# A change to a kernel

A Trainium2 kernel in raw Bass. Each change is traced through the code before it is run; then its result is given, and at the end why.

## The inputs

From the reference program:

~~~python
D_MODEL = 1024
BATCH = 1
SEQ = 512
DEPTH = 1
DEC_BATCH = 8
DEC_SEQ = 4
PAST_LEN = 256
PAGE_SIZE = 128
PLE_DIM = 256
D_FF = 2816
GLA_HEADS = 4
GLA_DK = 64
GLA_DV = 128
GLA_RANK = 16
GLA_GATE_TEMP = 16.0
GLA_CHUNK = 64
SB_HEADS = 8
SB_DH = 64
SB_QBLOCK = 128
SB_BIAS_INIT = -8.0
EPS = 1e-6
GLA_QK_W = GLA_HEADS * GLA_DK
GLA_V_W = GLA_HEADS * GLA_DV
SB_W = SB_HEADS * SB_DH
MIX_WIDTH = GLA_V_W + SB_W
IN_SIZES = (GLA_QK_W, GLA_QK_W, GLA_V_W, GLA_V_W, GLA_RANK, SB_W, SB_W, SB_W)
IN_WIDTH = 2 * GLA_QK_W + 2 * GLA_V_W + GLA_RANK + 3 * SB_W
kernel_name = 'hymba_gla_stickbreak_macaron_decoder_step'
_drawn_inputs = setup_inputs
def setup_inputs(seed: int = 0) -> dict:
    key = jax.random.key(seed)
    ks = jax.random.split(key, 40)
    n_pages = PAST_LEN // PAGE_SIZE
    used = DEC_BATCH * n_pages
    n_pool = used + used // 4
    def nrm(k, shape, scale=1.0):
        return jax.random.normal(k, shape, jnp.float32) * scale
    def gain(k, n):
        return 1.0 + nrm(k, (DEPTH, n), 0.05)
    page_table = jax.random.permutation(ks[0], n_pool)[:used].reshape(DEC_BATCH, n_pages).astype(jnp.int32)
    return {
        'x_prompt': nrm(ks[1], (BATCH, SEQ, D_MODEL)),
        'x_sample': nrm(ks[2], (DEC_BATCH, DEC_SEQ, D_MODEL)),
        'cache_sb_k': nrm(ks[3], (DEPTH, n_pool, PAGE_SIZE, SB_HEADS, SB_DH)),
        'cache_sb_v': nrm(ks[4], (DEPTH, n_pool, PAGE_SIZE, SB_HEADS, SB_DH)),
        'state_gla': nrm(ks[5], (DEPTH, DEC_BATCH, GLA_HEADS, GLA_DK, GLA_DV)),
        'page_table': page_table,
        'p_prompt': nrm(ks[6], (DEPTH, BATCH, SEQ, PLE_DIM)),
        'p_sample': nrm(ks[7], (DEPTH, DEC_BATCH, DEC_SEQ, PLE_DIM)),
        'f1_pre': gain(ks[8], D_MODEL),
        'f1_in': nrm(ks[9], (DEPTH, D_MODEL, 2 * D_FF), D_MODEL ** -0.5),
        'f1_out': nrm(ks[10], (DEPTH, D_FF, D_MODEL), D_FF ** -0.5),
        'f1_post': gain(ks[11], D_MODEL),
        'mix_pre': gain(ks[12], D_MODEL),
        'w_in': nrm(ks[13], (DEPTH, D_MODEL, IN_WIDTH), D_MODEL ** -0.5),
        'gate_w': nrm(ks[14], (DEPTH, GLA_RANK, GLA_QK_W), GLA_RANK ** -0.5),
        'gate_b': nrm(ks[15], (DEPTH, GLA_QK_W), 0.1),
        'gla_norm': gain(ks[16], GLA_DV),
        'sb_norm': gain(ks[17], SB_DH),
        'sb_bias': SB_BIAS_INIT + nrm(ks[28], (DEPTH, SB_HEADS), 0.1),
        'w_out': nrm(ks[18], (DEPTH, MIX_WIDTH, D_MODEL), MIX_WIDTH ** -0.5),
        'mix_post': gain(ks[19], D_MODEL),
        'f2_pre': gain(ks[20], D_MODEL),
        'f2_in': nrm(ks[21], (DEPTH, D_MODEL, 2 * D_FF), D_MODEL ** -0.5),
        'f2_out': nrm(ks[22], (DEPTH, D_FF, D_MODEL), D_FF ** -0.5),
        'f2_post': gain(ks[23], D_MODEL),
        'ple_pre': gain(ks[24], D_MODEL),
        'ple_w_gate': nrm(ks[25], (DEPTH, D_MODEL, D_MODEL), D_MODEL ** -0.5),
        'ple_w_up': nrm(ks[26], (DEPTH, PLE_DIM, D_MODEL), PLE_DIM ** -0.5),
        'ple_post': gain(ks[27], D_MODEL),
    }
def setup_inputs(seed=0):
    import zlib
    import numpy as np
    out = dict(_drawn_inputs(seed))
    spreads = {}
    factors = {'gla_norm': 3.476,
     'sb_bias': 8.0,
     'f2_pre': 2.957,
     'f2_post': 4.226,
     'ple_pre': 19.1,
     'ple_post': 3.482}
    for name, (base, spread) in spreads.items():
        noise = np.random.default_rng([zlib.crc32(name.encode()), seed]).standard_normal(out[name].shape)
        drawn = base * np.exp(spread * noise) if base else spread * noise
        out[name] = __import__('jax').numpy.asarray(drawn.astype(out[name].dtype))
    for name, factor in factors.items():
        out[name] = (out[name] * factor).astype(out[name].dtype)
    return out
~~~

## The kernel

This version passes the check below. Parts that the changes do not touch are left out, as marked.

~~~python
from contextlib import ExitStack
import concourse.bass as bass
from concourse import mybir
F32 = mybir.dt.float32
F32R = mybir.dt.float32r
I32 = mybir.dt.int32
U32 = mybir.dt.uint32
ALU = mybir.AluOpType
ACT = mybir.ActivationFunctionType
P = 128
D_MODEL = 1024
SEQ = 512
DEC_BATCH = 8
DEC_SEQ = 4
N_SAMPLE = DEC_BATCH * DEC_SEQ
T = SEQ + N_SAMPLE
HALF = T // 2
KD = D_MODEL // P
D_FF = 2816
N_PAGES = 2
PLE_DIM = 256
GLA_HEADS, GLA_DK, GLA_DV, GLA_RANK = 4, 64, 128, 16
SB_HEADS, SB_DH = 8, 64
# ... lines 24 to 28 left out
SLOT = 8 * 256
LEVELS = 7
CH = 128
N_CH = SEQ // CH
# ... lines 33 to 35 left out
GQ, GK, GG, SQ, SK, SV, GV = 0, 2, 4, 8, 12, 16, 20
REST = 20
# ... lines 38 to 40 left out
class Step:
    def __init__(self, c, i=0):
        self.c, self.i = c, i
        self.n = c + 2 * i
    def parity(self, base):
        return (base + self.c) % 2
    def half(self, base):
        return (base + self.c) // 2 + self.i
# ... lines 49 to 59 left out
def plan():
    at, w, t = {}, 0, 0
    parts = []
    for name in ("f1", "f2"):
# ... lines 64 to 70 stand in the diff
    for name, n_w, n_t in parts:
        at[name] = (w, t)
# ... lines 73 to 75 left out
def flat(ap):
    return ap.rearrange("p a t -> p (a t)")
def build(nc, a, o):
    at = plan()
# ... lines 80 to 89 left out
    with ctx:
# ... lines 91 to 94 left out
        PS = ctx.enter_context(nc.psum_tensor("PS", [P, 8, 512], F32))
        x = sb("x", [P, KD, 2, HALF])
        y = sb("y", [P, KD, 2, HALF])
        raw = sb("raw", [P, 2, SLOT])
        with nc.sbuf_tensor("w_hi", [P, 2, SLOT], F32R) as w_hi, nc.sbuf_tensor("w_lo", [P, 2, SLOT], F32R) as w_lo:
            pass
        hold_w = sb("hold_w", [P, 2, 2, SLOT])
        ident = sb("ident", [P, P])
        ones = sb("ones", [P, P])
        tri = sb("tri", [P, P])
        ones64 = sb("ones64", [P, P])
        neg_diag = sb("neg_diag", [P, P])
        with nc.sbuf_tensor("sum_r", [P, LEVELS, P], F32R) as sum_r:
# ... lines 108 to 117 left out
        bias = sb("bias", [P, SB_HEADS])
# ... lines 119 to 122 left out
        sum_sq = sb("sum_sq", [P, T])
        sq = sb("sq", [P, 2, T])
        rstd = sb("rstd", [P, 2, 2, HALF])
        with nc.sbuf_tensor("work_r", [P, 2 * T], F32R) as work_r:
# ... lines 127 to 129 left out
        with nc.sbuf_tensor("p_hi", [P, 2, T], F32R) as p_hi, nc.sbuf_tensor("p_lo", [P, 2, T], F32R) as p_lo:
            pass
        with nc.sbuf_tensor("w_extra", [P, 3 * 1280], F32R) as w_extra:
            pass
        extra = sb("extra", [P, 3 * 1280])
        with nc.sbuf_tensor("a_hi", [P, KD, T], F32R) as a_hi, nc.sbuf_tensor("a_lo", [P, KD, T], F32R) as a_lo:
            pass
        with ExitStack() as s:
            k_nat = sb("k_nat", [P, N_CH, 512], F32, s)
            v_nat = sb("v_nat", [P, N_CH, 512], F32, s)
            k_pages = sb("k_pages", [P, 4, 512], F32, s)
            new_nat = sb("new_nat", [N_SAMPLE, 3, 512], F32, s)
            w_hold = sb("w_hold", [P, 768], F32, s)
        hold_a = sb("hold_a", [P, 2 * KD * T])
        with nc.sbuf_tensor("h_hi", [P, G_MAX, T], F32R) as h_hi, nc.sbuf_tensor("h_lo", [P, G_MAX, T], F32R) as h_lo:
            pass
        with nc.sbuf_tensor("proj", [P, 24, 2, HALF], F32) as proj:
            pass
        with nc.sbuf_tensor("p_raw", [P, 2, T], F32) as p_raw, nc.sbuf_tensor("e", [P, KD, 2, HALF], F32) as e:
            pass
        hold_h = sb("hold_h", [P, 2 * G_MAX * T])
        def scratch(owner, at_, shape):
            n = 1
            for s_ in shape[1:]:
                n *= s_
            v = owner[0:shape[0], at_:at_ + n]
            if len(shape) == 3:
                return v.rearrange("p (a b) -> p a b", a=shape[1])
            if len(shape) == 4:
                return v.rearrange("p (a b c) -> p a b c", a=shape[1], b=shape[2])
            return v
        work_flat = work[:].rearrange("p a t -> p (a t)")
        gs = scratch(work_flat, 0, [P, 2, HALF])
        us = scratch(work_flat, T, [P, 2, HALF])
# ... lines 164 to 199 stand in the diff
        w_new = w_hold[0:N_SAMPLE, 512:768]
        o_wide = scratch(dead, 0, [P, 2, 512])
# ... lines 202 to 208 stand in the diff
        state = [scratch(sum_sq[:], 0, [P, N_CH, P]), scratch(la_raw[0], 0, [P, N_CH, P])]
        state_new = [scratch(hold_w[:, p, first_slot, :], KD * P, [P, DEC_BATCH, P]) for p in range(2)]
        state_old = [scratch(y_flat, 2 * p * T, [P, DEC_BATCH, P]) for p in range(2)]
# ... lines 212 to 227 left out
        LEVEL_AFTER = {1: 0}
# ... lines 229 to 233 left out
        names = """vec_in x_in0 x_in1 x_in2 x_in3 x_in4 x_in5 x_in6 x_in7 first_hi first_lo small_in first_in0 first_in1 first_in2 table_in page_in0 page_in1 page_in2 page_in3 page_in4 page_in5 page_in6 page_in7 vpage_in0 vpage_in1 vpage_in2 vpage_in3 vpage_in4 vpage_in5 vpage_in6 vpage_in7 vpage_in8 vpage_in9 vpage_in10 vpage_in11 vpage_in12 vpage_in13 vpage_in14 vpage_in15
# ... lines 235 to 240 left out
            setup_new zs_full zs_out n_out
            la_full la_sum la_abs la_log la_soft_ready cum_ready
# ... lines 243 to 249 stand in the diff
        page_in = [sig[f"page_in{n}"] for n in range(8)]
        vpage_in = [sig[f"vpage_in{n}"] for n in range(16)]
        W0 = {n: v[0] for n, v in at.items()}
        T0 = {n: v[1] for n, v in at.items()}
# ... lines 254 to 284 left out
        def full(eng, t, quad_free=None):
            eng.wait_ge(sig["psum_full"], t + 1)
        def ticket(st, name):
            base = T0[name]
            return base + st.n, st.parity(base), st.half(base)
# ... lines 290 to 296 stand in the diff
        def _(sp):
            def load(w, slot, parts, wait=True):
                if wait:
                    sp.wait_ge(sig["split_lo"], w - 1)
                for dst, src in parts:
                    sp.dma_start(dst, src).then_inc(raw_in[slot], 16)
            def up(name, g0):
                def parts(st, slot):
# ... lines 305 to 307 left out
            def down(name, g0, g):
                def parts(st, slot):
# ... lines 310 to 313 left out
            def packed(src, at_):
                def parts(st, slot):
# ... lines 316 to 321 left out
            def pages():
                page_no = [sp.value_load(table[0:1, j:j + 1], min_val=0, max_val=a["cache_sb_k"].shape[0] - 1)
                           for j in range(DEC_BATCH * N_PAGES)]
                def page(dst, cache, j, landed):
                    sp.dma_start(dst, cache[bass.ds(page_no[j], 1)].rearrange("a s n -> s (a n)")).then_inc(landed, 16)
                def key_page(j):
                    page(k_slot[j % 8], a["cache_sb_k"], j, page_in[j % 8])
# ... lines 329 to 350 stand in the diff
            load(1, 1, first(Step(1), 1), wait=False)
            sp.dma_start(bias[:], a["bias"]).then_inc(sig["small_in"], 16)
            sp.dma_start(gate_w[:], a["gate_w"][0]).then_inc(sig["small_in"], 16)
            sp.dma_start(table[:], a["page_table"].rearrange("b n -> (b n)").unsqueeze(0)).then_inc(sig["table_in"], 16)
            stage("f1_up0", GROUPS[0], first, first=2)
            for name in ("f1", "f2"):
# ... lines 357 to 361 left out
                if name == "f1":
# ... lines 363 to 365 left out
                    for n in range(REST):
                        w = W0["rest"] + n
                        load(w, w % 2, [(raw[:, w % 2, c * 512:(c + 1) * 512], a["w_rest"][n][:, c * 512:(c + 1) * 512])
                                        for c in range(2)])
# ... lines 370 to 376 stand in the diff
            stage("gate", 4, packed(a["ple_w_gate"], lambda st: st.n))
            for half in range(2):
                for k in range(0, KD, 2):
                    sp.wait_ge(sig["x_ready"], 16 * 3 + 8 * half + k + 2)
# ... lines 381 to 389 left out
        def _(pe):
# ... lines 391 to 393 left out
            def open_t(t):
                open_ticket(t, t % 2, t // 2)
# ... lines 396 to 494 left out
                    dense(quad, placed(name, st), tiles, n_k, rhs, ready).then_inc(sig["psum_full"], 1)
# ... lines 496 to 558 left out
            def rest_tile(n):
                st = Step(n)
                t, quad, use = ticket(st, "rest")
                weights(W0["rest"] + n)
                open_ticket(t, quad, use)
                dense(quad, placed("rest", st), 1, KD, A).then_inc(sig["psum_full"], 1)
            def gate_logits(p):
                t = T0["in"] + 2
                pe.wait_ge(psum_free[t % 2], t // 2 + 1)
                for half in range(2):
                    last = mm(PS[:, 2 + 4 * p + half, 0:HALF], gate_w[:, p * P:(p + 1) * P], glr[:, half],
                              start=True, stop=True)
                last.then_inc(sig["la_full"], 1)
            def values_turned(r):
                pe.wait_ge(sig["att_out"], 3)
                pe.wait_ge(sig["gv_out"], r)
                if r < 2:
                    for c in range(2):
                        for f in range(4):
                            last = nc.tensor.transpose(PS[:, 6 + c, f * P:(f + 1) * P],
                                                       flat(proj[:, GV + f])[:, (2 * r + c) * P:(2 * r + c + 1) * P], ident[:])
                else:
                    for f in range(4):
                        last = nc.tensor.transpose(PS[0:N_SAMPLE, 6, f * P:(f + 1) * P], flat(proj[:, GV + f])[:, SEQ:T],
                                                   ident[:])
                last.then_inc(sig["gv_full"], 1)
            def keys_turned(p):
                pe.wait_ge(sig["kl_ready"], p + 1)
                if p:
                    pe.wait_ge(sig["sn_out"], 4)
                    pe.wait_ge(sig["att_out"], LEVELS + 1 + 3)
                else:
                    pe.wait_ge(sig["gv_out"], 3)
                for c in range(N_CH):
                    nc.tensor.transpose(PS[:, 7, c * P:(c + 1) * P], kl[:, c * P:(c + 1) * P], ident[:])
                nc.tensor.transpose(PS[0:N_SAMPLE, 6, 64:64 + P], kl[:, SEQ:T], ident[:]).then_inc(sig["klt_full"], 1)
# ... lines 595 to 622 left out
            def chunk_states(p):
                pe.wait_ge(sig["klt_out"], p + 1)
                for c in range(N_CH):
                    for hh in range(2):
                        h = 2 * p + hh
                        last = mm(PS[64 * hh:64 * hh + 64, 7, c * P:(c + 1) * P],
                                  kl_nat[:, c, 64 * hh:64 * hh + 64], gv_nat[:, c, h * P:(h + 1) * P],
                                  start=True, stop=True)
                last.then_inc(sig["u_full"], 1)
            def sample_states(p, part):
                pe.wait_ge(sig["klb_ready"], p + 1)
                if part:
                    pe.wait_ge(sig["sn_out"], 4 * p + part)
                else:
                    pe.wait_ge(sig["state_ready"], N_CH * (p + 1))
                for n in range(2):
                    last = mm(PS[:, 7, n * 256:n * 256 + 256], kl_batch[:, 2 * part + n, :],
                              gv_new[:, p * 256:(p + 1) * 256], start=True, stop=True)
                last.then_inc(sig["sn_full"], 1)
            def sample_outs(p):
# ... lines 643 to 655 left out
            def outputs(p):
# ... lines 657 to 659 left out
                for hh in range(2):
                    h, r = 2 * p + hh, slice(64 * hh, 64 * hh + 64)
                    for c in range(N_CH):
                        tok = slice(c * P, (c + 1) * P)
                        last = mm(PS[:, 2 + hh, tok], gv_nat[:, c, h * P:(h + 1) * P], att[p][:, N_CH * hh + c, :],
                                  start=True, stop=(c == 0))
# ... lines 666 to 714 stand in the diff
                    p, u, r = Z_UNITS[n]
                    last = prompt_z(p, u, banks_)
                    if r is not None:
                        last = page_z(*r, banks_[0])
                last.then_inc(sig["z_full"], 1)
# ... lines 720 to 748 left out
            def pages_turned(bank):
                for n in range(4):
# ... lines 751 to 756 stand in the diff
                pe.wait_ge(sig["d_ready"], h)
                def both(out, mask, at_, n, start=False, stop=False):
# ... lines 759 to 762 left out
                both(PS[:, 4, :], tri_r, 0, 512, start=True, stop=True)
                both(PS[:, 5, 0:384], tri_r, 512, 384, start=True)
# ... lines 765 to 783 stand in the diff
                                last = mm(out[:, (j + 1) * P:SEQ], v_, w_[:, off[j]:off[j] + n], start=(j == 0), stop=False)
                            else:
                                last = mm(out[:, j * P:(j + 1) * P], v_, w_[:, j * P:(j + 1) * P], start=(j == 0),
                                          stop=(j in (0, 3)))
                last.then_inc(sig["o_full"], 1)
# ... lines 789 to 816 left out
            def sample_sums():
                pe.wait_ge(psum_free[T0["merge"] % 2], T0["merge"] // 2 + 1)
                pe.wait_ge(sig["sp_ready"], SB_HEADS + 2)
                new = slice(0, N_SAMPLE)
                mm(PS[:, 0, :], tri[:], s_past, start=True, stop=False)
                mm(PS[:, 0, 0:256], ones[:], s_past[:, 256:512], start=False, stop=False)
# ... lines 823 to 837 stand in the diff
                    head_sum(2)
# ... lines 839 to 842 left out
                    prompt_out(h // 2 - 1)
# ... lines 844 to 851 stand in the diff
            pe.wait_ge(sig["w_ready"], SB_HEADS + 2)
# ... lines 853 to 907 left out
        def _(act):
# ... lines 909 to 914 left out
            def split(st, name, t):
                nxt = Step(st.c + 1, st.i)
                if t is not None:
                    act.wait_ge(sig["psum_full"], t)
                split_into(slot_pair(W0[name] + nxt.c), nxt, name, widths[W0[name] + nxt.c])
# ... lines 920 to 1050 left out
            def pair_decays(p):
# ... lines 1052 to 1054 left out
                fn(decay_last[:, p, N_CH:], cum[:, p, SEQ + DEC_SEQ - 1:T:DEC_SEQ], ACT.Exp,
                   scale=1.0 / 16).then_inc(sig["last_ready"], 1)
# ... lines 1057 to 1063 left out
            def outputs(p):
                act.wait_ge(sig["sn_decayed"], p + 1)
                for hh in range(2):
                    h = 2 * p + hh
                    act.wait_ge(sig["og_full"], h + 1)
                    fn(flat(y[:, h])[:, 0:SEQ], PS[:, 2 + hh, :], ACT.Copy).then_inc(sig["og_out"], 1)
            def keys_out(p):
                act.wait_ge(sig["klt_full"], p + 1)
                if p:
                    act.wait_ge(sig["u_full"], p)
# ... lines 1074 to 1079 stand in the diff
                if n == 1:
                    for p in range(2):
                        act.wait_ge(sig["la_abs"], p + 1)
                        fn(la_soft[p], la_soft[p], ACT.Exp, scale=-1.0).then_inc(sig["la_log"], 1)
# ... lines 1084 to 1097 left out
                elif n == 18:
                    for t in (T0["rest"] + 6, T0["rest"] + 7):
                        act.wait_ge(psum_free[t % 2], t // 2 + 1)
                    nc.scalar.preload_act_table(ACT.Silu)
                    fn(proj[:, GG:GG + 4], proj[:, GG:GG + 4], ACT.Silu).then_inc(sig["gg_ready"], 1)
# ... lines 1103 to 1143 stand in the diff
            pairs = SB_HEADS // 2
            def head_square(i):
# ... lines 1146 to 1151 left out
            def head_log(i):
# ... lines 1153 to 1156 left out
                if i < 4:
                    for half in range(2):
                        ins = fn(rstd[:, i % 2, half, :], PS[:, M_BANKS[i][half], 0:HALF], ACT.Ln, bias=eps[:],
                                 scale=1.0 / GLA_DV)
# ... lines 1161 to 1163 left out
            def head_root(i):
# ... lines 1165 to 1167 left out
                fn(r, r, ACT.Exp, scale=-0.5).then_inc(sig["m_norm"], 1)
            def head_high(i):
                act.wait_ge(sig["m_ready"], i + 1)
                if i == 0:
                    act.wait_ge(sig["n_out"], 2)
# ... lines 1173 to 1185 stand in the diff
                elif h == 6:
                    log_part(SB_HEADS, s_past)
                    log_part(SB_HEADS + 1, s_new)
# ... lines 1189 to 1197 stand in the diff
                    split(Step(-1), "out", None)
                elif h == 6:
                    act.wait_ge(sig["state_stored"], 16 * 2)
# ... lines 1201 to 1295 left out
        def _(dve):
# ... lines 1297 to 1303 left out
            def split(st, name):
                nxt = Step(st.c + 1, st.i)
                split_into(slot_pair(W0[name] + nxt.c), nxt, name, widths[W0[name] + nxt.c])
# ... lines 1307 to 1559 left out
            def chunk_states(p):
                dve.wait_ge(sig["u_full"], p + 1)
                dve.wait_ge(sig["last_ready"], p + 1)
                v.tensor_copy(state[p][:, 0, :], PS[:, 7, 0:P]).then_inc(sig["state_ready"], 1)
                for c in range(1, N_CH):
                    dve.wait_ge(sig["state_ready"], N_CH * p + c)
                    v.scalar_tensor_tensor(state[p][:, c, :], state[p][:, c - 1, :], decay_last[:, p, c:c + 1],
                                           PS[:, 7, c * P:(c + 1) * P], ALU.mult, ALU.add).then_inc(sig["state_ready"], 1)
            def sample_states(p, part):
                dve.wait_ge(sig["sn_full"], 4 * p + part + 1)
                dve.wait_ge(sig["sn_decayed"], p + 1)
                for hh in range(2):
                    r = slice(64 * hh, 64 * hh + 64)
                    src = PS[r, 7, :].rearrange("p (b h v) -> p b h v", b=2, h=2)[:, :, hh, :]
                    st_ = state_new[p][r, 2 * part:2 * part + 2, :]
                    ins = v.tensor_tensor(st_, src, st_, ALU.add)
                ins.then_inc(sig["sn_out"], 1)
            def sample_outs(p):
                dve.wait_ge(sig["on_full"], p + 1)
                dve.wait_ge(sig["sn_decayed"], p + 1)
                src = PS[:, 6, 0:64].rearrange("p (b h t) -> p h b t", h=2, t=DEC_SEQ)
                dst = y[:, 2 * p:2 * p + 2].rearrange("p k a t -> p k (a t)")[:, :, SEQ:T].rearrange(
                    "p k (b t) -> p k b t", t=DEC_SEQ)
                v.tensor_copy(dst, src).then_inc(sig["on_out"], 1)
            for n in range(REST):
# ... lines 1585 to 1592 left out
                if n in LEVEL_AFTER and n >= 3:
# ... lines 1594 to 1597 left out
                    level_scores(g - 1)
                    if li and number(p, li) < 2 * LEVELS:
# ... lines 1600 to 1605 stand in the diff
                elif n == 10:
                    chunk_states(0)
# ... lines 1608 to 1617 left out
                    sample_states(1, n - 17)
                t, quad, use = ticket(Step(n), "rest")
# ... lines 1620 to 1635 stand in the diff
            def high(n):
                dve.wait_ge(sig["sp_ready"], n + 1)
                if n >= 2:
                    dve.wait_ge(sig["c_full"], n - 1)
                s_ = sb_s[n % 3]
                v.tensor_copy(sp_high[n % 2][0], s_[:, 0:512])
                v.tensor_copy(sp_high[n % 2][1], s_[:, 512:1280]).then_inc(sig["sp_high_ready"], 1)
            def low(n):
                dve.wait_ge(sig["sp_high_ready"], n + 1)
                for high_, first, end in zip(sp_high[n % 2], (0, 512), (512, 1280)):
                    ins = v.tensor_tensor(sp_low[n % 3][:, first:end], sb_s[n % 3][:, first:end], high_.bitcast(F32),
# ... lines 1647 to 1653 stand in the diff
                                z_[:, 512:1280].rearrange("p (a n) -> p a n", a=2), PS[:, 5:7, 0:384],
                                ALU.subtract).then_inc(sig["d_ready"], 1)
            def pair_out(p):
                dve.wait_ge(sig["o_full"], p + 1)
                v.tensor_copy(flat(y[:, 4 + p])[:, 0:SEQ], PS[:, 3, :]).then_inc(sig["o_out"], 1)
# ... lines 1659 to 1661 left out
            def sample_logits():
# ... lines 1663 to 1673 left out
                v.scalar_tensor_tensor(s_past, z_past, -1.0, z_past, ALU.mult, ALU.max).then_inc(sig["abs_ready"], 1)
                dve.wait_ge(sig["z_masked"], 1)
                v.scalar_tensor_tensor(s_new, z_new, -1.0, z_new, ALU.mult, ALU.max).then_inc(sig["abs_ready"], 1)
# ... lines 1677 to 1690 stand in the diff
                    split(Step(-1), "out")
                elif h == 6:
# ... lines 1693 to 1805 left out
                    v.tensor_tensor(flat(y[:, k]), work[:, c, :], flat(e[:, k]), ALU.mult).then_inc(sig["pg_out"], 1)
# ... lines 1807 to 1842 left out
        def _(pool):
# ... lines 1844 to 1854 left out
            pool.sem_inc(sig["masks_made"], 1)
# ... lines 1856 to 1908 left out
            pool.sem_inc(sig["masks_made"], 1)
# ... lines 1910 to 1972 left out
            pool.wait_ge(sig["small_in"], 32)
            for p in range(4):
# ... lines 1975 to 1985 stand in the diff
            pool.wait_ge(sig["state_stored"], 16 * 2)
# ... lines 1987 to 2024 left out
    arrays, ins = {}, {}
# ... lines 2026 to 2028 left out
        ins[name] = nc.dram_tensor(f"in_{name}", v.shape, mybir.dt.from_np(v.dtype), kind="ExternalInput").ap()
# ... lines 2030 to 2038 left out
~~~

## The check

Each version is built for the chip and then run in the instruction-level simulator with its race detector on. The run must end, and the outputs must be finite and agree with the reference within bounds. A version can fail by a data race, a semaphore race, a deadlock, NaN or inf, wrong values, a read of memory that it has not written, or a refusal by the build. The simulator fills memory that was never written with NaN and refuses most reads of bytes that still belong to an earlier tile.

## Change 1, to the kernel above

~~~diff
--- before.py
+++ after.py
@@ -64,7 +64,7 @@
         parts += [(f"{name}_up0", GROUPS[0], GROUPS[0]), (f"{name}_down0", KD, KD),
                   (f"{name}_up1", GROUPS[1], GROUPS[1]), (f"{name}_down1", KD, KD)]
         if name == "f1":
-            parts += [("in", 3, 3), ("rest", REST, REST), ("natural", 0, 2), ("merge", 0, KD), ("out", 4, 4)]
+            parts += [("in", 3, 3), ("rest", REST, REST), ("natural", 0, 0), ("merge", 0, KD), ("out", 4, 4)]
         else:
             parts += [("embed_first", 0, 1)]
     parts += [("embed", 1, 3), ("gate", 4, 4)]
@@ -164,36 +164,39 @@
         dead = proj[:, SV:SV + 8].rearrange("p k a t -> p (k a t)")
         extra_flat = extra[:]
         spare = [hold_w[:, n, (at["out"][0] + 1) % 2, :] for n in range(2)]
-        sb_z = [scratch(extra_flat, 1280 * n, [P, 1280]) for n in (1, 2)] + [scratch(spare[0], 0, [P, 1280])] + [
-            scratch(dead, 1280 * n, [P, 1280]) for n in range(3)]
+        first_slot, other_slot = at["out"][0] % 2, (at["out"][0] + 1) % 2
+        sb_z = [scratch(extra_flat, 0, [P, 1280]), raw[:, first_slot, 0:1280], scratch(spare[0], 0, [P, 1280]),
+                scratch(extra_flat, 2560, [P, 1280]), scratch(dead, 2560, [P, 1280]), raw[:, other_slot, 0:1280],
+                scratch(dead, 0, [P, 1280]), scratch(dead, 1280, [P, 1280])]
         gone = proj[:, GQ:GQ + 4].rearrange("p k a t -> p (k a t)")
-        sb_s = [scratch(spare[1], 0, [P, 1280]), scratch(extra_flat, 0, [P, 1280]), scratch(gone, 0, [P, 1280])]
+        sb_s = [scratch(gone, 0, [P, 1280]), scratch(extra_flat, 1280, [P, 1280]), scratch(spare[1], 0, [P, 1280])]
         spare_at = (at["out"][0] + 1) % 2
         h_row = h_hi[:].rearrange("p k t -> p (k t)")
-        sp_low = [w_lo[:, spare_at, 0:1280], w_extra[:, 0:1280], h_row[:, 0:1280]]
+        sp_low = [h_row[:, 0:1280], w_extra[:, 1280:2560], w_lo[:, spare_at, 0:1280]]
         sp_high = [(work_r[:, 0:512], h_row[:, 1280:2048]),
                    (work_r[:, 512:1024], w_hi[:, spare_at, 1280:SLOT])]
         ones_r, tri_r, ident_r, neg_r = [sum_r[:, n, :] for n in range(4)]
         x_flat = x[:].rearrange("p k a t -> p (k a t)")
         y_flat = y[:].rearrange("p k a t -> p (k a t)")
         sq_flat = sq[:].rearrange("p a t -> p (a t)")
-        Z_UNITS = [(0, 0, None), (0, 1, None), (0, 2, (0, 0)), (1, 0, None), (1, 1, (0, 1)), (1, 2, None), (2, 0, None),
-                   (2, 1, None), (2, 2, (1, 0)), (3, 0, None), (3, 1, (1, 1)), (3, 2, None)]
+        Z_UNITS = [(0, 1, None), (0, 0, None), (0, 2, None), (1, 0, None), (1, 1, None), (1, 2, (0, 0)), (2, 0, None),
+                   (2, 1, (0, 1)), (2, 2, None), (3, 0, None), (3, 1, (1, 0)), (3, 2, (1, 1))]
+        Z_FIRST = 5
         TURN = len(Z_UNITS)
-        Z_STEP = [(6, 7), (7, 9), (9, 10), (10, 12), (12, 13), (13, 13), (13, 13), (13, 13)]
+        Z_STEP = [(5, 7), (7, 9), (9, 10), (10, 12), (12, 13), (13, 13), (13, 13), (13, 13)]
         PAGE_UNIT = {r: n for n, (p, u, r) in enumerate(Z_UNITS) if r is not None}
         PAIR_READY = {p: n + 1 for n, (p, u, r) in enumerate(Z_UNITS) if u == 2}
         PAGE_ORDER = [N_PAGES * b + pg for g in range(2) for pg in range(N_PAGES) for b in range(4 * g, 4 * g + 4)]
-        raw_free = raw[:, at["out"][0] % 2, :]
         k_slot = [k_nat[:, c] for c in range(N_CH)] + [k_pages[:, c, :] for c in range(4)]
-        v_page = k_slot + [raw_free[:, c * 512:(c + 1) * 512] for c in range(4)] + [spare[1][:, c * 512:(c + 1) * 512] for c in range(4)]
+        v_page = k_slot + [spare[1][:, c * 512:(c + 1) * 512] for c in range(4)] + [
+            extra[:, c:c + 512] for c in (768, 2560, 3072)] + [sum_sq[:, 0:512]]
         q_block = scratch(sq_flat, 0, [P, 4, DEC_BATCH, 8])
         bias_cols = scratch(sq_flat, 256, [P, 2, 4, 32])
         neg_cols = scratch(sq_flat, 512, [N_SAMPLE, 2, 4, 32])
         z_new = scratch(sq_flat, 768, [N_SAMPLE, 256])
         z_past = scratch(dead, 3840, [P, 512])
-        s_past = scratch(gone, 0, [P, 512])
-        s_new = scratch(gone, 512, [N_SAMPLE, 256])
+        s_past = scratch(extra_flat, 0, [P, 512])
+        s_new = scratch(extra_flat, 512, [N_SAMPLE, 256])
         q_pad = [scratch(w_hold[:], 256 * p, [P, 2, P]) for p in range(3)] + [
             scratch(rstd[:, 0].rearrange("p a t -> p (a t)"), 0, [P, 2, P])]
         w_past = w_hold[:, 0:512]
@@ -202,7 +205,6 @@
         m_sq_buf = [scratch(spare[0], T * n, [P, T]) for n in range(2)]
         m_new = scratch(sq_flat, 0, [P, 128])
         M_BANKS = [(0, 1), (2, 7), (2, 7), (4, 5), (0, 1), (4, 5), (0, 1), (4, 5)]
-        first_slot, other_slot = at["out"][0] % 2, (at["out"][0] + 1) % 2
         att = [scratch(raw[:, p, :], KD * P, [P, 8, P]) for p in range(2)]
         la_raw = [rstd[:, 1].rearrange("p a t -> p (a t)"), scratch(extra_flat, 0, [P, T])]
         la_soft = [sum_sq[:], scratch(extra_flat, 2 * T, [P, T])]
@@ -243,7 +245,7 @@
             eb_ready qe_ready kl_diff kl_exp kl_ready klt_full klt_out klb_ready last_ready
             lev_diff lev_exp lev_q lev_k lev_full att_out u_full state_ready
             og_full og_out wide_out on_full on_out sn_full sn_decayed sn_out
-            gv_full gv_out so_out q_zero diag_half qz_ready k_stored v_stored nat_stored state_stored new_stored m_mid pg_ready pg_sig pg_out gg_ready m_sq m_norm m_ready sp_high_ready sp_low_ready sum_r_made ms_sq ms_sum ms_free ms_norm ms_ready half_full half_free y_half edge_sq pre_sq pre_add pre_ready pg_half""".split()
+            gv_full gv_out so_out q_zero diag_half qz_ready k_stored v_stored nat_stored state_stored new_stored m_mid pg_ready pg_sig pg_out gg_ready m_sq m_norm m_ready sp_high_ready sp_low_ready sum_r_made nat_full nat_out ms_sq ms_sum ms_free ms_norm ms_ready half_full half_free y_half edge_sq pre_sq pre_add pre_ready pg_half""".split()
         sig = {n: sem(n) for n in names}
         raw_in = [sig["raw_in0"], sig["raw_in1"]]
         psum_free = [sig["psum_free0"], sig["psum_free1"]]
@@ -290,7 +292,7 @@
         def embed_ticket(s_):
             return T0["embed"] + s_ - 1 if s_ else T0["embed_first"]
         def unit_banks(n):
-            return ((0, 1), (2, 7))[n % 2]
+            return ((0, 1), (4, 5), (4, 5))[n] if n < 3 else ((2, 7), (0, 1))[n % 2]
         FIRST = [(0, 512, sig["first_in0"]), (512, 1024, sig["first_in1"]), (1024, 2048, sig["first_in2"])]
         block = ctx.enter_context(nc.Block())
         @block.sync
@@ -329,22 +331,29 @@
                 full(sp, T0["rest"] + REST - 1)
                 for j in PAGE_ORDER[:8]:
                     key_page(j)
-                sp.wait_ge(sig["og_full"], GLA_HEADS)
-                sp.wait_ge(sig["new_stored"], 16 * 2)
-                for n in range(2):
-                    w = W0["out"] + n
-                    load(w, w % 2, out_parts(Step(n), w % 2), wait=False)
                 for j in PAGE_ORDER[8:]:
                     sp.wait_ge(sig["z_full"], PAGE_UNIT[0, j % N_PAGES] + 1)
                     key_page(j)
-                for j in range(DEC_BATCH * N_PAGES):
-                    if j == 0:
-                        sp.wait_ge(sig["z_full"], PAGE_UNIT[1, N_PAGES - 1] + 1)
-                    elif j == 8:
-                        sp.wait_ge(sig["split_lo"], W0["out"] + 1)
-                    elif j == 12:
-                        sp.wait_ge(sig["c_full"], SB_HEADS - 1)
+                def out_weight(n):
+                    w = W0["out"] + n
+                    load(w, w % 2, out_parts(Step(n), w % 2), wait=False)
+                def value_page(j):
                     page(v_page[j], a["cache_sb_v"], j, vpage_in[j])
+                sp.wait_ge(sig["new_stored"], 16 * 2)
+                sp.wait_ge(sig["o_full"], 1)
+                out_weight(0)
+                sp.wait_ge(sig["z_full"], PAGE_UNIT[1, N_PAGES - 1] + 1)
+                for j in range(8):
+                    value_page(j)
+                sp.wait_ge(sig["o_full"], 2)
+                sp.wait_ge(sig["state_stored"], 16 * 2)
+                for j in range(12, 16):
+                    value_page(j)
+                sp.wait_ge(sig["c_full"], 6)
+                for j in range(8, 12):
+                    value_page(j)
+                sp.wait_ge(sig["o_full"], 3)
+                out_weight(1)
             for k in range(KD):
                 sp.dma_start(x_flat[:, k * T:(k + 1) * T], a["x"][:, k, :]).then_inc(sig[f"x_in{k}"], 16)
             first = up("f1", 0)
@@ -370,7 +379,6 @@
                     out_parts = packed(a["w_out"], lambda st: st.n)
                     sp.wait_ge(sig["table_in"], 16)
                     pages()
-                    sp.wait_ge(sig["n_out"], 2)
                     stage("out", 4, out_parts, first=2)
             w = W0["embed"]
             load(w, w % 2, [(raw[:, w % 2, k * D_MODEL:(k + 1) * D_MODEL], a["ple_w_up"][:, k, :]) for k in range(2)])
@@ -666,49 +674,16 @@
                         if c:
                             last = mm(PS[:, 2 + hh, tok], state[p][r, c - 1, :], q_dec[p][r, tok], start=False, stop=True)
                     last.then_inc(sig["og_full"], 1)
-            for n in range(REST):
-                rest_tile(n)
-                if n == 0:
-                    gate_logits(0)
-                    gate_logits(1)
-                if n in LEVEL_AFTER:
-                    level(LEVEL_AFTER[n])
-                if n in (5, 6, 7):
-                    values_turned(n - 5)
-                elif n in (8, 14):
-                    keys_turned(n // 14)
-                elif n in (9, 15):
-                    chunk_states(n // 15)
-                    sample_outs(n // 15)
-                elif 10 <= n <= 13:
-                    sample_states(0, n - 10)
-                elif n >= 16:
-                    sample_states(1, n - 16)
-                if n >= 18:
-                    outputs(n - 18)
-            pe.wait_ge(sig["og_out"], GLA_HEADS)
-            pe.wait_ge(sig["sn_out"], 8)
-            pe.wait_ge(sig["on_out"], 2)
-            t = T0["natural"]
-            open_t(t)
-            pe.wait_ge(psum_free[(t - 1) % 2], (t - 1) // 2 + 1)
-            def natural_values():
-                for c in range(N_CH):
-                    for f in range(4):
-                        last = nc.tensor.transpose(PS[:, 3 + c, f * P:(f + 1) * P],
-                                                   flat(proj[:, SV + f])[:, c * P:(c + 1) * P], ident[:])
-                last.then_inc(sig["psum_full"], 1)
-            def natural_new():
-                t = T0["natural"]
-                pe.wait_ge(psum_free[t % 2], t // 2 + 1)
-                for f in range(4):
-                    last = nc.tensor.transpose(PS[0:N_SAMPLE, 3, f * P:(f + 1) * P], flat(proj[:, SV + f])[:, SEQ:T],
-                                               ident[:])
-                last.then_inc(sig["psum_full"], 1)
             def z_unit(n):
                 banks_ = unit_banks(n)
-                if n >= 2:
-                    pe.wait_ge(sig["z_out"], n - 1)
+                if n in (0, 1, 3):
+                    t = T0["rest"] + REST - (3, 2, None, 1)[n]
+                    pe.wait_ge(psum_free[t % 2], t // 2 + 1)
+                elif n == 4:
+                    pe.wait_ge(sig["og_out"], GLA_HEADS)
+                    pe.wait_ge(sig["sn_out"], 8)
+                else:
+                    pe.wait_ge(sig["z_out"], 2 if n == 2 else n - 1)
                 if n == TURN:
                     last = pages_turned(banks_[0])
                 else:
@@ -751,6 +726,44 @@
                     cols_ = slice(n * P, (n + 1) * P)
                     last = nc.tensor.transpose(PS[:, bank, cols_], z_past[:, cols_], ident[:])
                 return last
+            for n in range(REST):
+                if n == REST - 1:
+                    z_unit(0)
+                    z_unit(1)
+                    pe.wait_ge(sig["z_out"], 1)
+                rest_tile(n)
+                if n == REST - 1:
+                    z_unit(2)
+                if n == 0:
+                    gate_logits(0)
+                    gate_logits(1)
+                if n in LEVEL_AFTER:
+                    level(LEVEL_AFTER[n])
+                if n in (5, 6, 7):
+                    values_turned(n - 5)
+                elif n in (8, 14):
+                    keys_turned(n // 14)
+                elif n in (9, 15):
+                    chunk_states(n // 15)
+                    sample_outs(n // 15)
+                elif 10 <= n <= 13:
+                    sample_states(0, n - 10)
+                elif n >= 16:
+                    sample_states(1, n - 16)
+                if n >= 18:
+                    outputs(n - 18)
+            def natural(r):
+                if r:
+                    pe.wait_ge(sig["nat_out"], r)
+                else:
+                    pe.wait_ge(sig["og_out"], GLA_HEADS)
+                    pe.wait_ge(sig["on_out"], 2)
+                    for f in range(4):
+                        nc.tensor.transpose(PS[0:N_SAMPLE, 6, f * P:(f + 1) * P], flat(proj[:, SV + f])[:, SEQ:T], ident[:])
+                for f in range(4):
+                    last = nc.tensor.transpose(PS[:, 3, f * P:(f + 1) * P],
+                                               flat(proj[:, SV + f])[:, r * P:(r + 1) * P], ident[:])
+                last.then_inc(sig["nat_full"], 1)
             def prompt_sums(h):
                 parts = [sp_low[h % 3][:, a_:b_] for a_, b_ in ((0, 512), (512, 1280))]
                 pe.wait_ge(sig["sp_low_ready"], h + 1)
@@ -765,19 +778,24 @@
                 both(PS[:, 5, 0:384], ones_r, 128, 384)
                 both(PS[:, 5, 128:384], ones_r, 896, 256)
                 both(PS[:, 5, 256:384], ones_r, 1152, 128, stop=True)
+                if h == 0:
+                    pe.wait_ge(sig["nat_out"], 1)
                 both(PS[:, 6, 0:384], tri_r, 896, 384, start=True)
                 both(PS[:, 6, 0:256], ones_r, 256, 256)
                 both(PS[:, 6, 128:256], ones_r, 1152, 128)
                 both(PS[:, 6, 256:384], ones_r, 384, 128, stop=True).then_inc(sig["c_full"], 1)
             def prompt_out(p):
                 pe.wait_ge(sig["w_ready"], 2 * p + 2)
-                pe.wait_ge(sig["o_out"], p)
+                if p:
+                    pe.wait_ge(sig["o_out"], p)
+                else:
+                    pe.wait_ge(sig["nat_out"], N_CH)
                 off = [512, 896, 1152]
                 for j in range(4):
                     for wide in range(2 if j < 3 else 1):
                         for hh in range(2):
                             h = 2 * p + hh
-                            out, w_ = PS[64 * hh:64 * hh + 64, 3], sb_z[h % 6]
+                            out, w_ = PS[64 * hh:64 * hh + 64, 3], sb_z[h]
                             v_ = v_nat[:, j, h * SB_DH:(h + 1) * SB_DH]
                             if wide:
                                 n = (3 - j) * P
@@ -823,15 +841,11 @@
                 mm(PS[:, 0, 0:256], ones[new, :], s_new, start=False, stop=False)
                 mm(PS[:, 0, 256:512], ones[new, :], s_new, start=False, stop=True)
                 mm(PS[new, 1, 0:256], tri[new, new], s_new, start=True, stop=True).then_inc(sig["c_full"], 1)
-            for n in range(2):
-                z_unit(n)
-            natural_values()
-            z_unit(2)
-            natural_new()
             for quad in range(2):
                 pe.wait_ge(psum_free[quad], (T0["merge"] + 1 - quad) // 2)
-            for n in range(3, Z_STEP[0][0]):
+            for n in range(3, Z_FIRST):
                 z_unit(n)
+            natural(0)
             for h in range(SB_HEADS):
                 prompt_sums(h)
                 if h == 7:
@@ -844,8 +858,12 @@
                 if h == 6:
                     head_sum(0)
                     head_sum(1)
+                if h == 1:
+                    natural(3)
                 for n in range(*Z_STEP[h]):
                     z_unit(n)
+                    if n < Z_FIRST + 2:
+                        natural(n - Z_FIRST + 1)
                 if h == 5:
                     sample_z()
             n_pages = DEC_BATCH * N_PAGES
@@ -1074,6 +1092,32 @@
                     act.wait_ge(sig["klb_ready"], p)
                 fn(kl_nat, PS[:, 7, :].rearrange("p (c n) -> p c n", c=N_CH), ACT.Copy)
                 fn(kl_new[:], PS[0:N_SAMPLE, 6, 64:64 + P], ACT.Copy).then_inc(sig["klt_out"], 1)
+            act.wait_ge(sig["small_in"], 32)
+            def logits(n):
+                p, u, r = Z_UNITS[n]
+                banks_ = unit_banks(n)
+                act.wait_ge(sig["z_full"], n + 1)
+                first, width = ((0, 512), (512, 384), (896, 384))[u]
+                for hh in range(2):
+                    h = 2 * p + hh
+                    ins = fn(sb_z[h][:, first:first + width], PS[:, banks_[hh], 0:width], ACT.Identity,
+                             bias=bias[:, h:h + 1], scale=SB_DH ** -0.5)
+                if r is not None:
+                    g, pg = r
+                    c = 256 * pg + P * g
+                    ins = fn(z_past[:, c:c + P], PS[:, banks_[0], 384:512], ACT.Copy)
+                ins.then_inc(sig["z_out"], 1)
+            def log_part(n, s_):
+                act.wait_ge(sig["abs_ready"], n + 1)
+                fn(s_, s_, ACT.Exp, scale=-1.0).then_inc(sig["e_ready"], 1)
+                act.wait_ge(sig["e_ready"], n + 1)
+                fn(s_, s_, ACT.Ln, bias=1.0).then_inc(sig["soft_log"], 1)
+            def soft_part(h):
+                act.wait_ge(sig["z_out"], PAIR_READY[h // 2])
+                if h >= 3:
+                    act.wait_ge(sig["c_full"], h - 2)
+                fn(sb_s[h % 3], sb_z[h], ACT.Abs).then_inc(sig["abs_ready"], 1)
+                log_part(h, sb_s[h % 3])
             for n in range(REST):
                 if n + 1 < REST:
                     split(Step(n), "rest", T0["rest"] + n)
@@ -1103,41 +1147,20 @@
                     nc.scalar.preload_act_table_set("natural_log_exp_and_others")
                 elif n == 19:
                     outputs(0)
+                    logits(0)
+                    logits(1)
+                    logits(2)
                 if n in LEVEL_AFTER and n >= 3:
                     p, li = GLA_LEVELS[LEVEL_AFTER[n]]
                     if li and number(p, li) < 2 * LEVELS:
                         level_exp(number(p, li) + 1)
                 if n == 9:
                     pair_decays(1)
+            soft_part(0)
             outputs(1)
-            act.wait_ge(sig["small_in"], 32)
-            def logits(n):
-                p, u, r = Z_UNITS[n]
-                banks_ = unit_banks(n)
-                act.wait_ge(sig["z_full"], n + 1)
-                if u == 0 and p >= 3:
-                    act.wait_ge(sig["o_full"], p - 2)
-                first, width = ((0, 512), (512, 384), (896, 384))[u]
-                for hh in range(2):
-                    h = 2 * p + hh
-                    ins = fn(sb_z[h % 6][:, first:first + width], PS[:, banks_[hh], 0:width], ACT.Identity,
-                             bias=bias[:, h:h + 1], scale=SB_DH ** -0.5)
-                if r is not None:
-                    g, pg = r
-                    c = 256 * pg + P * g
-                    ins = fn(z_past[:, c:c + P], PS[:, banks_[0], 384:512], ACT.Copy)
-                ins.then_inc(sig["z_out"], 1)
-            def log_part(n, s_):
-                act.wait_ge(sig["abs_ready"], n + 1)
-                fn(s_, s_, ACT.Exp, scale=-1.0).then_inc(sig["e_ready"], 1)
-                act.wait_ge(sig["e_ready"], n + 1)
-                fn(s_, s_, ACT.Ln, bias=1.0).then_inc(sig["soft_log"], 1)
-            def soft_part(h):
-                act.wait_ge(sig["z_out"], PAIR_READY[h // 2])
-                if h >= 3:
-                    act.wait_ge(sig["c_full"], h - 2)
-                fn(sb_s[h % 3], sb_z[h % 6], ACT.Abs).then_inc(sig["abs_ready"], 1)
-                log_part(h, sb_s[h % 3])
+            soft_part(1)
+            for n in range(3, Z_FIRST + 1):
+                logits(n)
             def weight(n, w_):
                 act.wait_ge(sig["d_ready"], n + 1)
                 fn(w_, w_, ACT.Exp).then_inc(sig["w_ready"], 1)
@@ -1173,13 +1196,6 @@
                 elif i == 4:
                     act.wait_ge(sig["ms_ready"], 1)
                 fn(a_hi[:, i, :], merged(i), ACT.Copy).then_inc(sig["a_hi_ready"], 1)
-            for n in range(3):
-                logits(n)
-            soft_part(0)
-            logits(3)
-            logits(4)
-            soft_part(1)
-            logits(5)
             for h in range(SB_HEADS):
                 if h + 2 < SB_HEADS:
                     soft_part(h + 2)
@@ -1189,9 +1205,9 @@
                     act.wait_ge(sig["o_full"], 2)
                     head_square(0)
                     head_square(1)
-                weight(h, sb_z[h % 6])
+                weight(h, sb_z[h])
                 for n in range(*Z_STEP[h]):
-                    if n < TURN:
+                    if Z_FIRST < n < TURN:
                         logits(n)
                 if h == 5:
                     act.wait_ge(sig["psum_full"], T0["merge"])
@@ -1600,6 +1616,11 @@
                         level_diff(number(p, li) + 1)
                 elif n == 18:
                     level_scores(2 * LEVELS + 1)
+                    dve.wait_ge(sig["masks_made"], 2)
+                    dve.wait_ge(sig["att_out"], 2 * (LEVELS + 1))
+                    for dst, mask in ((ones_r, ones), (tri_r, tri), (ident_r, ident), (neg_r, neg_diag)):
+                        ins = v.tensor_copy(dst, mask[:])
+                    ins.then_inc(sig["sum_r_made"], 1)
                 if n == 9:
                     pair_diffs(1)
                     new_keys(0)
@@ -1620,16 +1641,11 @@
                 full(dve, t)
                 v.tensor_tensor(proj[:, REST_TILE[n]], banks(quad, 0, 2), rstd[:, 0], ALU.mult).then_inc(psum_free[quad], 1)
             sample_states(1, 3)
-            dve.wait_ge(sig["masks_made"], 2)
-            for dst, mask in ((ones_r, ones), (tri_r, tri), (ident_r, ident), (neg_r, neg_diag)):
-                ins = v.tensor_copy(dst, mask[:])
-            ins.then_inc(sig["sum_r_made"], 1)
-            t = T0["natural"]
-            full(dve, t)
-            v.tensor_copy(v_nat[:], PS[:, 3:7, :]).then_inc(psum_free[t % 2], 1)
-            t = T0["natural"] + 1
-            full(dve, t)
-            v.tensor_copy(new_nat[:, 1], PS[0:N_SAMPLE, 3, :]).then_inc(psum_free[t % 2], 1)
+            def natural_out(r):
+                dve.wait_ge(sig["nat_full"], r + 1)
+                if r == 0:
+                    v.tensor_copy(new_nat[:, 1], PS[0:N_SAMPLE, 6, :])
+                v.tensor_copy(v_nat[:, r], PS[:, 3, :]).then_inc(sig["nat_out"], 1)
             def softplus(n, z_, s_):
                 dve.wait_ge(sig["soft_log"], n + 1)
                 v.scalar_tensor_tensor(s_, z_, 0.0, s_, ALU.max, ALU.add).then_inc(sig["sp_ready"], 1)
@@ -1647,7 +1663,7 @@
                                           ALU.subtract)
                 ins.then_inc(sig["sp_low_ready"], 1)
             def exponents(h):
-                z_ = sb_z[h % 6]
+                z_ = sb_z[h]
                 dve.wait_ge(sig["c_full"], h + 1)
                 v.tensor_tensor(z_[:, 0:512], z_[:, 0:512], PS[:, 4, :], ALU.subtract)
                 v.tensor_tensor(z_[:, 512:1280].rearrange("p (a n) -> p a n", a=2),
@@ -1677,14 +1693,20 @@
             softplus(0, sb_z[0], sb_s[0])
             high(0)
             low(0)
+            natural_out(0)
             softplus(1, sb_z[1], sb_s[1])
             high(1)
             for h in range(SB_HEADS):
                 exponents(h)
                 if h + 1 < SB_HEADS:
                     low(h + 1)
+                if h == 0:
+                    natural_out(1)
+                    natural_out(2)
+                elif h == 1:
+                    natural_out(3)
                 if h + 2 < SB_HEADS:
-                    softplus(h + 2, sb_z[(h + 2) % 6], sb_s[(h + 2) % 3])
+                    softplus(h + 2, sb_z[h + 2], sb_s[(h + 2) % 3])
                     high(h + 2)
                 if h == 5:
                     sample_logits()
@@ -1975,11 +1997,8 @@
                 then(g.tensor_copy(bias_cols[:, :, p].rearrange("p g (h n) -> p g h n", h=2),
                                    bias[:, 2 * p:2 * p + 2].unsqueeze(1).unsqueeze(3).broadcast_to([P, 2, 2, 4 * DEC_SEQ])))
             pool.sem_inc(sig["setup_new"], 1)
-            t = T0["natural"]
-            pool.wait_ge(psum_free[t % 2], t // 2 + 1)
+            pool.wait_ge(sig["nat_out"], N_CH)
             pool.dma_start(o[3][0, 0].rearrange("(c p) h d -> p c (h d)", p=P), v_nat[:]).then_inc(sig["v_stored"], 16)
-            t = T0["natural"] + 1
-            pool.wait_ge(psum_free[t % 2], t // 2 + 1)
             pool.dma_start(o[5][0].rearrange("b t h d -> (b t) (h d)"), new_nat[:, 1, :]).then_inc(sig["nat_stored"], 16)
             pool.wait_ge(sig["m_ready"], KD)
             pool.dma_start(p_raw[:], a["p"]).then_inc(sig["p_in"], 16)
~~~

### Trace

Step 1. The diff in its own order.
- `plan`: "natural" goes from two tickets to none, so the T numbers after "rest" move down by two. W numbers do not move.
- Scratch: `sb_z` grows from six buffers to eight, two of them in `raw`. `sb_s` and `sp_low` are permuted; `s_past`/`s_new` go to `extra`; `v_page` 8 to 15 get new homes.
- `Z_UNITS` is reordered, `Z_FIRST` is new and the first entry of `Z_STEP` changes.
- `unit_banks`: units 0 to 2 use (0,1), (4,5), (4,5); later units alternate (2,7) and (0,1).
- New semaphores `nat_full` and `nat_out`.
- SP: out weights and value pages get new waits; `n_out` >= 2 before "out" is removed.
- PE: units 0 and 1 run before rest tile 19, unit 2 right after it. `natural(r)` uses bank 3, and bank 6 at r=0.
- ACT: `logits(0..2)` move into n == 19, and `soft_part(0)` comes before `outputs(1)`.
- DVE: masks are rounded at n == 18; `natural_out` replaces the ticketed copies.
- Pool: value stores wait on `nat_out` >= 4.

Step 2. Parity of the slots. D_FF 2816 is 22 tiles of 128, split over two groups. Each f1 costs 22 + 8 + 8 = 38 weights and 38 tickets. "in" is 38..40, "rest" 41..60, "natural" is empty, "out" starts at W 61. Thus `first_slot` = 61 % 2 = 1 and `other_slot` = 0. T agrees: rest tile 17 is ticket 58, quad 0; tile 18 is 59, quad 1; tile 19 is 60, quad 0.

Step 3. Is bank reuse ordered around rest tile 19? `z_unit(0)` waits for tile 17 to leave quad 0 and writes banks 0 and 1. `z_unit(1)` waits for tile 18 and uses 4 and 5. `pe.wait_ge(sig["z_out"], 1)` holds rest tile 19 until unit 0 is read. Unit 2 waits `z_out` >= 2. Unit 3 in (0,1) waits for ticket 60. Unit 4 in (2,7) waits `og_out` 4 and `sn_out` 8. Unit 5 in (0,1) waits `z_out` >= 4. These banks match the quads of step 2 and the order holds.

Step 4. Can n = 19 deadlock? PE needs `z_out` 1. ACT reaches `logits(0)` after `outputs(0)`, which needs `og_full` 2, given by PE at n = 18, and `sn_decayed` 1. The last ACT split, at n = 18, needs ticket 58 complete. DVE at n = 18 waits `att_out` 16 after its last level scores. No cycle appears in printed lines.

Step 5. Buffers of pair 0. `sb_z[0]` is `extra` 0..1280. `sb_z[1] = raw[:, first_slot, 0:1280]` is raw slot 1, columns 0..1280. But `att = [scratch(raw[:, p, :], KD * P, [P, 8, P]) ...]` puts `att[1]` at raw slot 1, columns 1024..2048. The two share columns 1024..1280, which are `att[1][:, 0, :]` and `att[1][:, 1, :]`. Which accesses touch them, and when?

Step 6. Writes. `logits(0)` is unit (0,1), columns 512..896; `logits(1)` is unit (0,0), columns 0..512. Neither reaches 1024. `logits(2)` is unit (0,2): first = 896, width 384, so `fn(sb_z[h][:, first:first + width], ...)` with h = 1 writes raw slot 1 columns 896..1280. Its only wait is `act.wait_ge(sig["z_full"], n + 1)`, here 3. The preceding `outputs(0)` on ACT waits `og_full` 1 and 2 only, which covers the readers of `att[0]`.

Step 7. Reads. PE at n == 19 runs `rest_tile(19)`, `z_unit(2)`, then `sample_states(1, 3)`, then `outputs(1)`. The last uses `att[p][:, N_CH * hh + c, :]` with p = 1. For hh = 0, c = 0 and c = 1 it reads columns 1024..1152 and 1152..1280. These matmuls come after `z_unit(2)`, whose increment releases `logits(2)`. Would an ACT wait hold the write until they finish? `og_full` >= 3 would show it, but that wait sits in ACT's `outputs(1)`, issued after `logits(2)` and `soft_part(0)`. It does not close.

Step 8. Could hidden waits at the head of PE's `outputs` order the pair? A wait there can only delay the reads. That cannot put them before the ACT write, because PE issues them after the unit that releases it. If a hidden wait put the write first, the scores would be replaced by stick-breaking logits and the outputs would be wrong. Nothing printed makes such an order. The Trainium skill's architecture page says engines run in parallel and synchronise only through semaphores. So this is an unordered SBUF write against a read. The overlap depends on `first_slot` being 1; with 0 the victim would be `att[0]`, already covered by `og_full` 2. Step 2 gives 1.

Step 9. `soft_part(0)` writes `gone` columns 0..1280 before `outputs(1)` on ACT. If `q_dec[1]` lies in the GQ tiles it would meet the same reader, but its placement is left out. No finding rests on it.

Step 10. In-place splits. `gone` and `h_row` 0..1280 both begin at the h/proj overlay. `extra` and `w_extra` 1280..2560 match, as do `spare[1]` and `w_lo` of the spare slot. Each `sp_low` still covers its own `sb_s`.

Step 11. Later storage. Out weight 0 fills raw slot 1 after `o_full` 1, when `sb_z[1]` has been consumed. Out weight 1 fills slot 0 after `o_full` 3, past `sb_z[5]`. Value pages 12 to 15 use `extra` 768..1280, 2560..3584 and `sum_sq`, after `o_full` 2 and `state_stored`; heads 0 and 3 are consumed by then. Pages 8 to 11 cover `spare[1]` after `c_full` 6, when `sp_low[2]` for head 5 has been read. `s_past` ends at 512 and `s_new` at 768, clear of page 12.

Step 12. `natural(0)` writes banks 3 and 6 after `og_out` 4 and `on_out` 2. `prompt_sums(0)` waits `nat_out` 1 before bank 6, and `prompt_out(0)` waits `nat_out` 4 before bank 3. Rounds 1, 2 and 3 each wait for the previous copy. `PS[:, 3]` is never read and written unordered here.

Step 13. Weighing. Most of the reshuffle is guarded by lines found above. The fault is `logits(2)` writing raw slot 1, columns 1024..1280, against PE `outputs(1)` reading `att[1]`. It holds on every schedule, since no semaphore chain joins the ACT write to those matmuls. Corrupted GLA prompt outputs for head 2 would be the numerical effect, but the race detector should meet the unordered pair first. The forecast is a data race.

Verdict before the run: it fails with a data race (chance of passing: 8 in 100).

### Result

The version failed with a data race.

~~~text
RaceCondition: Single-core race (core 0)
WRITE(raw) without proper synchronization with prior op READ(raw) which is PE instruction #4635, but this WRITE is only synchronized with PE instructions through #4632.
Prior Instruction I-3961 :  PE Matmult wait:S[og_out]>=2 out=[dt.float32@PS_set+1024:[[4096, 128], [1, 128]]] in=[dt.float32@raw_set+3072:[[4096, 128], [1, 128]], dt.float32@y_set+2432:[[4352, 128], [1, 128]]] start_tensor_calc=True stop_tensor_calc=True tile_size=(128, 128) tile_position=(0, 0) 
Current Instruction I-7687 : ACT Activation out=[dt.float32@raw_set+2944:[[4096, 128], [1, 384]]] in=[dt.float32@PS_set+2560:[[4096, 128], [1, 384]], dt.float32@bias_set+1:[[8, 128], [1, 1]], 0.125, 0] func=ActivationFunctionType.Identity  update:S[z_out]++1
~~~

## Trying a fix

Step 7 found it. `raw_set+3072` is `att[1]`'s first block, read by PE `outputs(1)`. The write `raw_set+2944` is `logits(2)`, head 1 (`bias_set+1`), 384 columns from 2048 + 896, ordered only through PE #4632 against the read's #4635. It needs a count of `og_full` first.

~~~diff
--- before.py
+++ after.py
@@ -1150,4 +1150,5 @@
                     logits(0)
                     logits(1)
+                    act.wait_ge(sig["og_full"], GLA_HEADS)
                     logits(2)
                 if n in LEVEL_AFTER and n >= 3:
~~~

`og_full` reaches 4 only after PE has read both heads of `att[1]`, so the write into `raw` follows them. The count also covers `soft_part(0)` over `gone`, should `q_dec[1]` lie there as step 9 asks. PE's `outputs(1)` needs `og_out` 2, already given by `outputs(0)`, and `z_unit(2)` needs only `logits(1)`, so no printed cycle appears. The eight moved buffers may still hide a second race behind left-out placements. Chance of passing: 62 in 100.

The patched version failed with a data race.

~~~text
RaceCondition: Single-core race (core 0)
READ(proj) without proper synchronization with prior op WRITE(proj) which is Activation instruction #276, but this READ is only synchronized with Activation instructions through #273.
Prior Instruction I-7771 : ACT Activation out=[dt.float32@proj_set+12928:[[13056, 128], [1, 128]]] in=[dt.float32@PS_set+384:[[4096, 128], [1, 128]], 0, 1, 0] func=ActivationFunctionType.Copy  update:S[z_out]++1
Current Instruction I-4284 :  PE Matmult out=[dt.float32@PS_set+1408:[[4096, 128], [1, 128]]] in=[dt.float32@ident_set:[[128, 128], [1, 128]], dt.float32@proj_set+12928:[[13056, 128], [1, 128]]] start_tensor_calc=True stop_tensor_calc=True is_transpose=True tile_size=(128, 128) tile_position=(0, 0)  update:S[z_full]++1
~~~

### A second try, on top of the first

The first race is gone; another that it hid now shows. `dead` starts at column 8704 of `proj`, so `z_past` starts at 12544, and 12928 is its last block, c = 384, that is g = 1, pg = 1. Change 1's `Z_UNITS` moves (1, 1) from unit 10 to unit 11. ACT `logits(11)` therefore copies it from bank 0 (`PS_set+384`) and raises `z_out` to 12. PE's `z_unit(12)` is TURN: `pages_turned` transposes that block into bank 2 (`PS_set+1408`). Its wait, `n - 1`, asks for 11 only, enough to free banks (2, 7) and formerly enough for the last page block too. The read needs count 12. The bank rule is right for units 5 to 11, so only TURN needs the larger count; returning the page to unit 10 would undo the new order.

~~~diff
--- before.py
+++ after.py
@@ -684,5 +684,5 @@
                     pe.wait_ge(sig["sn_out"], 8)
                 else:
-                    pe.wait_ge(sig["z_out"], 2 if n == 2 else n - 1)
+                    pe.wait_ge(sig["z_out"], 2 if n == 2 else TURN if n == TURN else n - 1)
                 if n == TURN:
                     last = pages_turned(banks_[0])
~~~

At `z_out` 12 every copy into `z_past` has finished, and so have the reads of banks 0 and 1. PE issues unit 11 at h = 3 and TURN at h = 4; ACT runs `logits(11)` at h = 3, after `weight(3)`, whose sums PE has already issued. No cycle appears. Later value-page loads and left-out sample lines could still hold a third fault from the moved buffers, so the outcome stays open. Chance of passing: 66 in 100.

The patched version passed the check.

The run confirms the pair of waits, not run on a chip. The first wait alone was run and left the second race; the second wait was not run alone. The fault is cured, with more order than needed: count 3 covers the shared `raw` columns. Count 4 also protects `gone` if `q_dec[1]` lies there, a guess. Given up is `logits(2)` and `soft_part(0)` beside PE's `outputs(1)`. Exchanging the slots of `att[0]` and `att[1]` is another place to mend the overlap in `raw`. "The eight moved buffers" is false: `sb_z[2]` stayed at `spare[0]`.

## Why change 1 failed

Two rules decide the case. First, a buffer read on another engine may be overwritten only after a semaphore wait, direct or through a chain, that covers its last reader; the Trainium skill's architecture page says that engines are ordered by semaphores alone. Before the change no `sb_z` lay in `raw`, and ACT wrote its first logits after its own `outputs(1)`. A chip could overwrite the scores before they are read; not run.

Second, a wait that frees a bank need not cover the data that the same unit reads. The count has to reach the last producer of each input. Before the change the last page sat at index 10, so one count served both purposes.

The trace in hindsight. The forecast of a data race was right. Step 7 decided it, on the overlap of step 5 and the write range of step 6. Step 8 reasoned about hidden waits at the head of PE `outputs`; the first message shows one, `og_out` >= 2, which ACT's `outputs(0)` meets, and it orders nothing here.

Step 9 rested on the left-out placement of `q_dec[1]`. The patched version does not settle it, since its wait for `og_full` 4 comes before `soft_part(0)` as well.

Step 1 is inexact in calling `sb_s` and `sp_low` permuted: the middle entry of each also moves from column 0 to column 1280, as step 10 has it.

The trace missed the second race. Step 3 checked the `z_out` waits for the reuse of banks around rest tile 19, but no step followed the reordered page entries of `Z_UNITS` to their reader, `pages_turned`. The run after the first try showed it.

To carry over. When a scratch buffer moves into storage that other work uses, or its first write moves earlier, compute the slot and columns, then find a wait or an explicit drain that covers the last read of each old tenant there before that write. When a list of work units is reordered, recount each wait that stands for a unit's position, for the data it reads as well as for the bank it frees.
